# Reordering the TensorE start-up sequence around the first norm's sum and the first modulation products

A Trainium2 kernel in raw Bass, reviewed for correctness before it was run.

## The reference

~~~python
import math
import jax, jax.numpy as jnp
from jax import lax
import numpy as np
D_MODEL = 1024
BATCH = 1
SEQ = 256
DEPTH = 2
GRID_W = 64
CTX_LEN = 256
N_MOD = 9
D_FF = 2816
EPS = 1e-6
ROPE_BASE = 10000.0
RET_WIDTH = D_MODEL // 2
RET_HEADS = 4
RET_HEAD_DIM = RET_WIDTH // RET_HEADS
RET_CHUNK = 128
S5_WIDTH = D_MODEL - RET_WIDTH
S5_GROUP = 16
S5_GROUPS = S5_WIDTH // S5_GROUP
S5_STATE = 64
S5_DT_MIN = 0.001
S5_DT_MAX = 0.1
AB_IN_WIDTH = 4 * RET_WIDTH + S5_WIDTH
NA_HEADS = 16
NA_HEAD_DIM = D_MODEL // NA_HEADS
NA_KH_MAX = 8
NA_KW = 16
NA_QBLOCK_W = 16
NA_KSPAN_W = 2 * NA_KW
NEG_INF = -1e30
kernel_name = "hybrid_retention_s5_natten_macaron_dit"
def rms_norm(x, g):
    xf = x.astype(jnp.float32)
    y = xf * lax.rsqrt(jnp.mean(xf * xf, axis=-1, keepdims=True) + EPS)
    return (y * g.astype(jnp.float32)).astype(x.dtype)
def modulate(x, g, shift, scale):
    return rms_norm(x, g) * (1 + scale) + shift
def swiglu(h, w1, w2):
    a, b = jnp.split(h @ w1, 2, axis=-1)
    return (jax.nn.silu(a) * b) @ w2
def axial_rope(x, row, col):
    dh = x.shape[-1]
    half = dh // 2
    quarter = half // 2
    inv = ROPE_BASE ** (-jnp.arange(0, half, 2, dtype=jnp.float32) / half)
    def rot(xp, pos):
        ang = pos.astype(jnp.float32)[:, None] * inv[None, :]
        cos = jnp.cos(ang)[None, :, None, :].astype(x.dtype)
        sin = jnp.sin(ang)[None, :, None, :].astype(x.dtype)
        x1, x2 = xp[..., :quarter], xp[..., quarter:]
        return jnp.concatenate([x1 * cos - x2 * sin, x2 * cos + x1 * sin], axis=-1)
    return jnp.concatenate([rot(x[..., :half], row), rot(x[..., half:], col)], axis=-1)
def retention_scan(q, k, v, log_gamma, s0):
    B, H, L, dk = q.shape
    dv = v.shape[-1]
    C = RET_CHUNK
    N = L // C
    qc = q.reshape(B, H, N, C, dk)
    kc = k.reshape(B, H, N, C, dk)
    vc = v.reshape(B, H, N, C, dv)
    pos = jnp.arange(C, dtype=jnp.float32)
    lg = log_gamma[:, None]
    diff = pos[:, None] - pos[None, :]
    dmask = jnp.where(diff >= 0, jnp.exp(lg[:, :, None] * jnp.maximum(diff, 0.0)), 0.0)
    inner = jnp.einsum('bhnid,bhnjd->bhnij', qc, kc) * dmask[None, :, None]
    o_inner = jnp.einsum('bhnij,bhnje->bhnie', inner, vc)
    k_w = jnp.exp(lg * (C - 1 - pos))
    kv = jnp.einsum('bhnjd,bhnje->nbhde', kc * k_w[None, :, None, :, None], vc)
    chunk_decay = jnp.exp(log_gamma * C)[None, :, None, None]
    def step(s, kv_n):
        return chunk_decay * s + kv_n, s
    s_final, s_prev = lax.scan(step, s0, kv)
    q_w = jnp.exp(lg * (pos + 1.0))
    o_cross = jnp.einsum('bhnid,nbhde->bhnie', qc * q_w[None, :, None, :, None], s_prev)
    return (o_inner + o_cross).reshape(B, H, L, dv), s_final
def retention_mixer(q_l, k_l, v_l, g_l, q_c, k_c, v_c, g_c, decay_logit, row, col, need_ctx):
    def heads(t):
        return t.reshape(t.shape[0], t.shape[1], RET_HEADS, RET_HEAD_DIM)
    def tr(t):
        return jnp.swapaxes(t, 1, 2).astype(jnp.float32)
    kscale = RET_HEAD_DIM ** -0.5
    ql = tr(axial_rope(heads(q_l), row, col))
    kl = tr(axial_rope(heads(k_l), row, col) * kscale)
    vl = tr(heads(v_l))
    qc = tr(heads(q_c))
    kc = tr(heads(k_c) * kscale)
    vc = tr(heads(v_c))
    log_gamma = jax.nn.log_sigmoid(decay_logit.astype(jnp.float32))
    s0 = jnp.zeros((q_l.shape[0], RET_HEADS, RET_HEAD_DIM, RET_HEAD_DIM), jnp.float32)
    def flip(t):
        return jnp.flip(t, axis=2)
    oc_f, sc_f = retention_scan(qc, kc, vc, log_gamma[0], s0)
    oc_b, sc_b = retention_scan(flip(qc), flip(kc), flip(vc), log_gamma[1], s0)
    ol_f, _ = retention_scan(ql, kl, vl, log_gamma[0], sc_f)
    ol_b, _ = retention_scan(flip(ql), flip(kl), flip(vl), log_gamma[1], sc_b)
    def finish(o, g):
        o = o * lax.rsqrt(jnp.mean(o * o, axis=-1, keepdims=True) + EPS)
        Bo, Ho, Lo, do = o.shape
        o = jnp.swapaxes(o, 1, 2).reshape(Bo, Lo, Ho * do)
        return (o * jax.nn.silu(g.astype(jnp.float32))).astype(g.dtype)
    y_l = finish(ol_f + flip(ol_b), g_l)
    y_c = finish(oc_f + flip(oc_b), g_c) if need_ctx else None
    return y_l, y_c
def _ssm_combine(e1, e2):
    a1, b1 = e1
    a2, b2 = e2
    return a1 * a2, a2 * b1 + b2
def ssm_scan(lam_bar, bu):
    a = jnp.broadcast_to(lam_bar, bu.shape)
    _, xs = lax.associative_scan(_ssm_combine, (a, bu), axis=1)
    return xs
def s5_mixer(u_lat, u_ctx, lam_re, lam_im, log_dt, b_re, b_im, c_re, c_im, d_skip, glu_w, glu_b, need_ctx):
    B, L, _ = u_lat.shape
    Lc = u_ctx.shape[1]
    ul = u_lat.astype(jnp.float32).reshape(B, L, S5_GROUPS, S5_GROUP)
    uc = u_ctx.astype(jnp.float32).reshape(B, Lc, S5_GROUPS, S5_GROUP)
    dsk = d_skip.astype(jnp.float32).reshape(S5_GROUPS, S5_GROUP)
    ys_l = dsk * ul
    ys_c = dsk * uc
    for direction in range(2):
        lam = lax.complex(jnp.minimum(lam_re[direction].astype(jnp.float32), -1e-4),
                          lam_im[direction].astype(jnp.float32))
        dt = jnp.exp(log_dt[direction].astype(jnp.float32))[:, None]
        lam_bar = jnp.exp(lam * dt)
        b_bar = ((lam_bar - 1.0) / lam)[..., None] * lax.complex(
            b_re[direction].astype(jnp.float32), b_im[direction].astype(jnp.float32))
        c_mat = lax.complex(c_re[direction].astype(jnp.float32), c_im[direction].astype(jnp.float32))
        if direction == 0:
            order = lambda t: t
        else:
            order = lambda t: jnp.flip(t, axis=1)
        bu_c = jnp.einsum('gpk,blgk->blgp', b_bar, order(uc).astype(jnp.complex64))
        x_c = ssm_scan(lam_bar, bu_c)
        bu_l = jnp.einsum('gpk,blgk->blgp', b_bar, order(ul).astype(jnp.complex64))
        bu_l = bu_l.at[:, 0].add(lam_bar * x_c[:, -1])
        x_l = ssm_scan(lam_bar, bu_l)
        ys_l = ys_l + order(jnp.einsum('gkp,blgp->blgk', c_mat, x_l).real)
        if need_ctx:
            ys_c = ys_c + order(jnp.einsum('gkp,blgp->blgk', c_mat, x_c).real)
    def glu(y, Ly):
        y = jax.nn.gelu(y.reshape(B, Ly, S5_WIDTH))
        y = y * jax.nn.sigmoid(y @ glu_w.astype(jnp.float32) + glu_b.astype(jnp.float32))
        return y.astype(u_lat.dtype)
    y_l = glu(ys_l, L)
    y_c = glu(ys_c, Lc) if need_ctx else None
    return y_l, y_c
def ab_mixer(h_lat, h_ctx, w_in, w_out, decay_logit, lam_re, lam_im, log_dt, b_re, b_im,
             c_re, c_im, d_skip, glu_w, glu_b, row, col, need_ctx):
    cuts = [RET_WIDTH, 2 * RET_WIDTH, 3 * RET_WIDTH, 4 * RET_WIDTH]
    ql, kl, vl, gl, ul = jnp.split(h_lat @ w_in, cuts, axis=-1)
    qc, kc, vc, gc, uc = jnp.split(h_ctx @ w_in, cuts, axis=-1)
    r_l, r_c = retention_mixer(ql, kl, vl, gl, qc, kc, vc, gc, decay_logit, row, col, need_ctx)
    s_l, s_c = s5_mixer(ul, uc, lam_re, lam_im, log_dt, b_re, b_im, c_re, c_im, d_skip, glu_w, glu_b, need_ctx)
    y_l = jnp.concatenate([r_l, s_l], axis=-1) @ w_out
    y_c = (jnp.concatenate([r_c, s_c], axis=-1) @ w_out) if need_ctx else None
    return y_l, y_c
def na_mixer(h_lat, h_ctx, w_qkv, w_o, rpb, need_ctx):
    B, S, _ = h_lat.shape
    rows = S // GRID_W
    kh = min(NA_KH_MAX, rows)
    H, dh = NA_HEADS, NA_HEAD_DIM
    scale = dh ** -0.5
    q, k, v = jnp.split(h_lat @ w_qkv, 3, axis=-1)
    qc, kc, vc = jnp.split(h_ctx @ w_qkv, 3, axis=-1)
    q_g = q.reshape(B, rows, GRID_W, H, dh) * scale
    k_g = k.reshape(B, rows, GRID_W, H, dh)
    v_g = v.reshape(B, rows, GRID_W, H, dh)
    k_c = kc.reshape(B, -1, H, dh)
    v_c = vc.reshape(B, -1, H, dh)
    n_cb = GRID_W // NA_QBLOCK_W
    row_start = jnp.clip(jnp.arange(rows) - kh // 2, 0, rows - kh)
    qcol = np.arange(GRID_W).reshape(n_cb, NA_QBLOCK_W)
    kcol0 = np.clip(np.arange(n_cb) * NA_QBLOCK_W - NA_KW // 2, 0, GRID_W - NA_KSPAN_W)
    kcol = kcol0[:, None] + np.arange(NA_KSPAN_W)
    wstart = np.clip(qcol - NA_KW // 2, 0, GRID_W - NA_KW)
    kc3 = kcol[:, None, :]
    col_valid = jnp.asarray((kc3 >= wstart[..., None]) & (kc3 < wstart[..., None] + NA_KW))
    col_rel = np.clip(kc3 - qcol[..., None], -(NA_KW - 1), NA_KW - 1) + NA_KW - 1
    bias_cols = rpb.astype(jnp.float32)[:, :, col_rel]
    n_loc = kh * NA_KSPAN_W
    def row_block(args):
        r, r0, q_r = args
        k_rows = lax.dynamic_slice_in_dim(k_g, r0, kh, axis=1)
        v_rows = lax.dynamic_slice_in_dim(v_g, r0, kh, axis=1)
        k_blk = k_rows[:, :, kcol]
        v_blk = v_rows[:, :, kcol]
        qb = q_r.reshape(B, n_cb, NA_QBLOCK_W, H, dh)
        s_loc = jnp.einsum('bjqhd,bijlhd->bhjqil', qb, k_blk).astype(jnp.float32)
        rel_r = r0 + jnp.arange(kh) - r + NA_KH_MAX - 1
        bias = jnp.moveaxis(bias_cols[:, rel_r], 1, 3)
        s_loc = jnp.where(col_valid[:, :, None, :], s_loc + bias, NEG_INF)
        s_ctx = jnp.einsum('bjqhd,bkhd->bhjqk', qb, k_c).astype(jnp.float32)
        s = jnp.concatenate([s_loc.reshape(B, H, n_cb, NA_QBLOCK_W, n_loc), s_ctx], axis=-1)
        p = jax.nn.softmax(s, axis=-1).astype(v_g.dtype)
        p_loc = p[..., :n_loc].reshape(B, H, n_cb, NA_QBLOCK_W, kh, NA_KSPAN_W)
        p_ctx = p[..., n_loc:]
        o = (jnp.einsum('bhjqil,bijlhd->bjqhd', p_loc, v_blk)
             + jnp.einsum('bhjqk,bkhd->bjqhd', p_ctx, v_c))
        return o.reshape(B, GRID_W, H * dh)
    o = lax.map(row_block, (jnp.arange(rows), row_start, jnp.moveaxis(q_g, 1, 0)))
    y_l = jnp.moveaxis(o, 0, 1).reshape(B, S, H * dh) @ w_o
    y_c = None
    if need_ctx:
        q_cc = qc.reshape(B, -1, H, dh) * scale
        s = jnp.einsum('bqhd,bkhd->bhqk', q_cc, k_c).astype(jnp.float32)
        p = jax.nn.softmax(s, axis=-1).astype(v_c.dtype)
        oc = jnp.einsum('bhqk,bkhd->bqhd', p, v_c)
        y_c = oc.reshape(B, -1, H * dh) @ w_o
    return y_l, y_c
def setup_inputs(seed: int = 0) -> dict:
    key = jax.random.key(seed)
    ks = jax.random.split(key, 32)
    n_even = (DEPTH + 1) // 2
    n_odd = DEPTH // 2
    nrm = jax.random.normal
    D, F = D_MODEL, D_FF
    x = nrm(ks[0], (BATCH, SEQ, D), jnp.float32)
    c = nrm(ks[1], (BATCH, D), jnp.float32)
    ctx = nrm(ks[2], (BATCH, CTX_LEN, D), jnp.float32)
    c_ctx = nrm(ks[3], (D,), jnp.float32)
    w_mod = nrm(ks[4], (DEPTH, D, N_MOD * D), jnp.float32) * (0.5 * D ** -0.5)
    b_mod = nrm(ks[5], (DEPTH, N_MOD * D), jnp.float32) * 0.02
    norm_g = 1.0 + 0.02 * nrm(ks[6], (DEPTH, 3, D), jnp.float32)
    ffn_w1 = nrm(ks[7], (DEPTH, 2, D, 2 * F), jnp.float32) * D ** -0.5
    ffn_w2 = nrm(ks[8], (DEPTH, 2, F, D), jnp.float32) * F ** -0.5
    w_in_ab = nrm(ks[9], (n_even, D, AB_IN_WIDTH), jnp.float32) * D ** -0.5
    w_out_ab = nrm(ks[10], (n_even, D, D), jnp.float32) * D ** -0.5
    base_logit = jnp.log(2.0 ** (5.0 + jnp.arange(RET_HEADS, dtype=jnp.float32)) - 1.0)
    ret_decay_logit = base_logit + 0.01 * nrm(ks[11], (n_even, 2, RET_HEADS), jnp.float32)
    gp = (n_even, 2, S5_GROUPS, S5_STATE)
    s5_lam_re = -0.5 + 0.01 * nrm(ks[12], gp, jnp.float32)
    s5_lam_im = math.pi * jnp.arange(S5_STATE, dtype=jnp.float32) + 0.01 * nrm(ks[13], gp, jnp.float32)
    s5_log_dt = jax.random.uniform(ks[14], (n_even, 2, S5_GROUPS), jnp.float32,
                                   math.log(S5_DT_MIN), math.log(S5_DT_MAX))
    bsh = (n_even, 2, S5_GROUPS, S5_STATE, S5_GROUP)
    s5_b_re = nrm(ks[15], bsh, jnp.float32) * (2 * S5_GROUP) ** -0.5
    s5_b_im = nrm(ks[16], bsh, jnp.float32) * (2 * S5_GROUP) ** -0.5
    csh = (n_even, 2, S5_GROUPS, S5_GROUP, S5_STATE)
    s5_c_re = nrm(ks[17], csh, jnp.float32) * (2 * S5_STATE) ** -0.5
    s5_c_im = nrm(ks[18], csh, jnp.float32) * (2 * S5_STATE) ** -0.5
    s5_d = nrm(ks[19], (n_even, S5_WIDTH), jnp.float32)
    s5_glu_w = nrm(ks[20], (n_even, S5_WIDTH, S5_WIDTH), jnp.float32) * S5_WIDTH ** -0.5
    s5_glu_b = 0.02 * nrm(ks[21], (n_even, S5_WIDTH), jnp.float32)
    na_w_qkv = nrm(ks[22], (n_odd, D, 3 * D), jnp.float32) * D ** -0.5
    na_w_o = nrm(ks[23], (n_odd, D, D), jnp.float32) * D ** -0.5
    na_rpb = 0.02 * nrm(ks[24], (n_odd, NA_HEADS, 2 * NA_KH_MAX - 1, 2 * NA_KW - 1), jnp.float32)
    final_g = 1.0 + 0.02 * nrm(ks[25], (D,), jnp.float32)
    return {"x": x, "c": c, "ctx": ctx, "c_ctx": c_ctx, "w_mod": w_mod, "b_mod": b_mod,
            "norm_g": norm_g, "ffn_w1": ffn_w1, "ffn_w2": ffn_w2, "w_in_ab": w_in_ab,
            "w_out_ab": w_out_ab, "ret_decay_logit": ret_decay_logit, "s5_lam_re": s5_lam_re,
            "s5_lam_im": s5_lam_im, "s5_log_dt": s5_log_dt, "s5_b_re": s5_b_re, "s5_b_im": s5_b_im,
            "s5_c_re": s5_c_re, "s5_c_im": s5_c_im, "s5_d": s5_d, "s5_glu_w": s5_glu_w,
            "s5_glu_b": s5_glu_b, "na_w_qkv": na_w_qkv, "na_w_o": na_w_o, "na_rpb": na_rpb,
            "final_g": final_g}
def reference(x, c, ctx, c_ctx, w_mod, b_mod, norm_g, ffn_w1, ffn_w2, w_in_ab, w_out_ab,
              ret_decay_logit, s5_lam_re, s5_lam_im, s5_log_dt, s5_b_re, s5_b_im, s5_c_re, s5_c_im,
              s5_d, s5_glu_w, s5_glu_b, na_w_qkv, na_w_o, na_rpb, final_g):
    S = x.shape[1]
    t = jnp.arange(S)
    row = t // GRID_W
    col = t % GRID_W
    h = x
    hc = ctx
    sc = jax.nn.silu(c)
    scc = jax.nn.silu(c_ctx)
    for layer in range(DEPTH):
        last = layer == DEPTH - 1
        i = layer // 2
        ml = jnp.split((sc @ w_mod[layer] + b_mod[layer])[:, None, :], N_MOD, axis=-1)
        mc = jnp.split((scc @ w_mod[layer] + b_mod[layer])[None, None, :], N_MOD, axis=-1)
        h = h + 0.5 * ml[2] * swiglu(modulate(h, norm_g[layer, 0], ml[0], ml[1]), ffn_w1[layer, 0], ffn_w2[layer, 0])
        hc = hc + 0.5 * mc[2] * swiglu(modulate(hc, norm_g[layer, 0], mc[0], mc[1]), ffn_w1[layer, 0], ffn_w2[layer, 0])
        a_l = modulate(h, norm_g[layer, 1], ml[3], ml[4])
        a_c = modulate(hc, norm_g[layer, 1], mc[3], mc[4])
        if layer % 2 == 0:
            y_l, y_c = ab_mixer(a_l, a_c, w_in_ab[i], w_out_ab[i], ret_decay_logit[i], s5_lam_re[i],
                                s5_lam_im[i], s5_log_dt[i], s5_b_re[i], s5_b_im[i], s5_c_re[i], s5_c_im[i],
                                s5_d[i], s5_glu_w[i], s5_glu_b[i], row, col, not last)
        else:
            y_l, y_c = na_mixer(a_l, a_c, na_w_qkv[i], na_w_o[i], na_rpb[i], not last)
        h = h + ml[5] * y_l
        h = h + 0.5 * ml[8] * swiglu(modulate(h, norm_g[layer, 2], ml[6], ml[7]), ffn_w1[layer, 1], ffn_w2[layer, 1])
        if not last:
            hc = hc + mc[5] * y_c
            hc = hc + 0.5 * mc[8] * swiglu(modulate(hc, norm_g[layer, 2], mc[6], mc[7]), ffn_w1[layer, 1], ffn_w2[layer, 1])
    return rms_norm(h, final_g)
_drawn_inputs = setup_inputs
def setup_inputs(seed=0):
    import zlib
    import numpy as np
    out = dict(_drawn_inputs(seed))
    spreads = {}
    factors = {'norm_g': 6.636,
     's5_lam_re': 64.0,
     's5_lam_im': 52.712,
     's5_log_dt': 58.992,
     's5_b_re': 64.0,
     's5_b_im': 64.0,
     's5_c_re': 64.0,
     's5_c_im': 64.0,
     's5_glu_b': 32.244,
     'na_rpb': 188.625,
     'final_g': 22.93}
    for name, (base, spread) in spreads.items():
        noise = np.random.default_rng([zlib.crc32(name.encode()), seed]).standard_normal(out[name].shape)
        drawn = base * np.exp(spread * noise) if base else spread * noise
        out[name] = __import__('jax').numpy.asarray(drawn.astype(out[name].dtype))
    for name, factor in factors.items():
        out[name] = (out[name] * factor).astype(out[name].dtype)
    return out
~~~

## The kernel before

This version passed the check below.

Parts that the change does not touch are left out, as marked.

~~~python
from contextlib import ExitStack
import numpy as np
import concourse.bass as bass
from concourse import mybir
F32 = mybir.dt.float32
F32R = mybir.dt.float32r
ALU = mybir.AluOpType
ACT = mybir.ActivationFunctionType
AX = mybir.AxisListType
P = 128
D = 1024
KT = D // P
NCTX = 256
NLAT = 256
T = NCTX + NLAT
HALVES = ((0, 0, NCTX), (1, NCTX, T))
FF = 2816
BLOCKS = (12, 10)
N_MOD = 9
GRID_W = 64
NH = 16
RELH, RELW = 15, 31
UNITS = 2 * NH
EPS = 1e-6
SUB = 512
SUBS = N_MOD * D // SUB
SUB_OPS = 2 * KT
FIRST_SUBS = 4
SEGMENTS = (
# ... lines 30 to 36 left out
BASE, SIZE, ORDER = {}, {}, []
# ... lines 38 to 42 left out
TILES = _n
H_BASE = {}
# ... lines 45 to 49 left out
H_END = _n
MOD_BESIDE = {"ffn0.up0": 4, "ffn0.down0": 10, "ffn0.up1": 14, "ffn1.up0": 19, "ffn1.up1": 25, "ffn2.up0": 30}
XS_D = 262
MAGIC = 1.5 * 2 ** 23
LN2_HI, LN2_LO = 0.693359375, -2.12194440e-4
TWO_PI = float(np.nextafter(np.float32(2 * np.pi), np.float32(0)))
KSCALE = float(P) ** -0.5
STATE = ("lre", "lim", "ldt", "k", "r", "t", "dt", "a", "u", "sin", "shalf", "em1", "rad", "cm1", "cos", "nre",
         "wre", "wim", "x0", "x1", "x2", "l0r", "l0i", "l1r", "l1i", "l2r", "l2i", "l3r", "l3i", "l4r", "l4i")
C_IDENT, C_SWAP, C_COS, C_SIN, C_STEP, C_WINDOW = 0, 128, 256, 512, 768, 1024
C_END = 1088
# ... lines 61 to 85 left out
def program(nc, i, out, dbg=None, stop=None):
    with ExitStack() as ctx:
        def sem(name):
            return ctx.enter_context(nc.semaphore(name))
        def sbuf(name, shape, dt=F32, scope=ctx):
            return scope.enter_context(nc.sbuf_tensor(name, shape, dt))
# ... lines 92 to 121 left out
        ps_all = ctx.enter_context(nc.psum_tensor("ps_all", [P, 4, 512], F32))
        ps = [ps_all[:, 2 * n:2 * n + 2] for n in range(2)]
        bank = [ctx.enter_context(nc.psum_tensor(f"bank{n}", [P, 512], F32)) for n in range(4)]
# ... lines 125 to 217 left out
        NORM_OF = (0, 2, 3, 5)
# ... lines 219 to 236 left out
        def halves(t0):
            return [x for x in HALVES if x[1] >= t0]
        def col(norm, which):
            return (norm // 3) * N_MOD * KT + (3 * (norm % 3) + which) * KT
        NORM_BESIDE = {"ffn0.down1": 1, "ab_out": 2, "ffn1.down1": 3, "ffn2.down1": 4, "na_out": 5, "ffn3.down1": 6}
        def norm_first(norm):
            return 0 if norm == 0 else (KT - 1 if "down" in last_h_tile(norm) else KT - 2)
        def last_h_tile(norm):
            return {1: "ffn0.down1", 2: "ab_out", 3: "ffn1.down1", 4: "ffn2.down1", 5: "na_out", 6: "ffn3.down1"}[norm]
        start_row = normed[0:2, :, :]
        vt = sq[:].rearrange("p s (n j) -> p s n j", n=4)
# ... lines 248 to 413 left out
        def _(act):
# ... lines 415 to 449 left out
            def down(segment):
# ... lines 451 to 472 left out
                else:
                    for t in range(tiles):
                        step(t, t % 2, t == 0)
            def norm(k_norm):
                t0 = NORM_T0[k_norm]
                for k in range(norm_first(k_norm), KT):
# ... lines 479 to 503 left out
            def mixer0():
                S, R = s5_sem, ret_sem
                norm(1)
                for j in range(2):
                    split_hi(BASE["s5_in"] + j + 1, 2048, 1 - j)
# ... lines 509 to 618 left out
            def mixer1():
                N = na_sem
                norm(4)
                for segment in ("na_q", "na_k", "na_v"):
                    for j in range(4):
# ... lines 624 to 672 left out
            for f in range(4):
# ... lines 674 to 677 left out
                if not runs(f"ffn{f}"):
                    break
                norm(NORM_OF[f])
                for b in range(2):
                    up(f"ffn{f}.up{b}")
                    down(f"ffn{f}.down{b}")
            if not stop:
                norm(6)
                for k in range(KT):
                    act.wait_ge(out_turned, k + 1)
# ... lines 688 to 691 left out
        def _(dve):
# ... lines 693 to 746 left out
            def down(segment):
# ... lines 748 to 769 left out
                body(SIZE[segment] // 2 - 1, True)
            def norm(k_norm):
                t0 = NORM_T0[k_norm]
                g = (k_norm // 3) * 24 + (k_norm % 3) * KT
# ... lines 774 to 783 left out
            def mixer0():
                S, R = s5_sem, ret_sem
                norm(1)
                dve.wait_ge(S["rows"], 64)
                nc.vector.tensor_copy(prow[:, 2, :].rearrange("p (g s) -> p g s", g=2),
# ... lines 789 to 1087 left out
            def mixer1():
                N = na_sem
                norm(4)
                b = bias[:].rearrange("p h r c -> p (h r) c")
                window = const[:, C_WINDOW:C_WINDOW + GRID_W].rearrange("p (a c) -> p a c", a=1).broadcast_to([P, 8, GRID_W])
# ... lines 1093 to 1164 left out
            for f in range(4):
# ... lines 1166 to 1169 left out
                if not runs(f"ffn{f}"):
                    break
                norm(NORM_OF[f])
                for b in range(2):
                    up(f"ffn{f}.up{b}")
# ... lines 1175 to 1186 left out
        def _(pool):
            def add_squares(k_norm):
# ... lines 1189 to 1191 left out
                for k in range(1, KT - 1):
# ... lines 1193 to 1195 left out
                    nc.gpsimd.tensor_tensor(sq_acc[:, t0:T], sq[:, 0, t0:T] if k == 1 else sq_acc[:, t0:T],
                                            sq[:, k % 2, t0:T], ALU.add).then_inc(sq_summed, 2 if k == 1 else 1)
            def norm(k_norm):
                t0 = NORM_T0[k_norm]
                add_squares(k_norm)
# ... lines 1201 to 1218 left out
            def mixer0():
                S = s5_sem
                norm(1)
                pool.wait_ge(S["pads"], 1)
                pool.wait_ge(S["tables"], 2)
# ... lines 1224 to 1260 left out
            def mixer1():
                norm(4)
            nc.gpsimd.memset(half_pi[:], float(np.pi / 2)).then_inc(g_split, 2)
            for f in range(4):
# ... lines 1265 to 1268 left out
                if not runs(f"ffn{f}"):
                    break
                norm(NORM_OF[f])
                for b in range(2):
                    up(f"ffn{f}.up{b}")
# ... lines 1274 to 1276 left out
        def _(pe):
# ... lines 1278 to 1323 left out
            def mod_sum(s):
# ... lines 1325 to 1334 left out
                mm.then_inc(mod_summed, 1)
            def norm(k_norm):
                t0 = NORM_T0[k_norm]
                pe.wait_ge(sq_summed, KT * k_norm + KT - 1)
# ... lines 1339 to 1341 left out
            def mixer0():
                S, R = s5_sem, ret_sem
                norm(1)
                pe.wait_ge(S["spread"], 1)
                for n in range(3):
# ... lines 1347 to 1366 left out
                                if ri:
                                    pe.wait_ge(S["c_copied"], d + 1)
                                for q in range(4):
                                    mm = turn(bank[d][:, q * P:(q + 1) * P], crow[:, ri, d, q].rearrange("p a s -> p (a s)"))
                                mm.then_inc(S["c_turned"], 1)
                def turn_w(pair, slot):
                    pe.wait_ge(S["w"], pair + 1)
                    if not early(pair, 1):
                        pe.wait_ge(S["vt"], pair)
                    for n in range(4):
                        mm = turn(bank[0][:, n * P:(n + 1) * P],
                                  wb[:, slot].rearrange("p d r s c -> p (d r) (s c)")[:, n])
                    mm.then_inc(S["turned"], 1)
                def inputs_to_state(pair, slot):
                    pe.wait_ge(S["vt"], pair + 1)
                    if not early(pair, 2):
                        pe.wait_ge(S["rot"], pair - 1)
                    u = us[:, bass.ds(pair, 1), :].rearrange("p a j -> p (a j)")
                    v = bank[1 + slot]
                    for n in range(4):
                        mm = pe.matmul(v[:, n * P:(n + 1) * P], vt[:, slot, n, :], u, start=True, stop=True)
                    mm.then_inc(S["v"], 1)
                def kernel_products(pair, slot):
                    pe.wait_ge(S["cre"], pair + 1)
                    pe.wait_ge(S["cim"], pair + 1)
                    if not early(pair, 1):
                        pe.wait_ge(S["k"], pair)
                    for s in range(4):
                        wide = 0 if s < 2 else 1
                        for d, ri in ((wide, 0), (1 - wide, 0), (1 - wide, 1), (wide, 1)):
                            lhs = wb[:, slot, d, ri, 3 if d == 0 else 0, :]
                            at = 3 - s if d == 0 else 8 + 4 - s
                            a, b = (0, 4) if d == wide else ((s, 4) if d == 0 else (0, s + 1))
                            mm = pe.matmul(ps_sum[32 * s:32 * s + 32, 32 * a:32 * b], lhs,
                                           cp[:, slot, ri, at + a:at + b, :].rearrange("p n c -> p (n c)"),
                                           start=(d == wide and ri == 0), stop=(d == wide and ri == 1))
                    mm.then_inc(S["kmm"], 1)
                def outputs(pair, slot, q, m):
                    pe.wait_ge(S["k"], pair + 1)
                    pe.wait_ge(S["x"], pair + 1)
                    u = us[:, bass.ds(pair, 1), :].rearrange("p a j -> p (a j)")
                    o = ps_all[:, bass.ds(m, 1), q * P:(q + 1) * P].rearrange("p a j -> p (a j)")
                    pe.matmul(o, kt[:, slot, :], u, start=True, stop=False)
                    for d in range(2):
                        for ri in range(2):
                            lhs = cp[:, slot, ri, 4 + 4 * d:8 + 4 * d, :].rearrange("p n c -> p (n c)")
                            x = xs[:, slot, XS_D * d + 130 * ri:XS_D * d + 130 * ri + 130].rearrange("p (b j) -> p b j", b=2)[:, :, d:d + 64]
                            mm = pe.matmul(o, lhs, x, start=False, stop=(d == 1 and ri == 1))
                    mm.then_inc(S["y"], 1)
                def pair_body(it, q, more=True):
                    pair, slot = 4 * it + q, q % 2
                    kernel_products(pair, slot)
                    if q:
                        outputs(pair - 1, 1 - slot, q - 1, it)
                    elif not early(it, 1):
                        outputs(pair - 1, 1, 3, it - 1)
                    if more:
                        turn_w(pair + 1, 1 - slot)
                        inputs_to_state(pair + 1, 1 - slot)
                pe.wait_ge(S["pads"], 1)
                for j in (4, 5):
                    pe.wait_ge(ps_free[j % 2], (BASE["ret_in"] + j) // 2 + 1)
                pe.wait_ge(R["rope"], 8)
                turn_w(0, 0)
                inputs_to_state(0, 0)
                for q in range(4):
                    pair_body(0, q)
                with pe.Fori(1, 3) as it:
                    for q in range(4):
                        pair_body(it, q)
                for q in range(4):
                    pair_body(3, q, q < 3)
                outputs(15, 1, 3, 3)
                pe.wait_ge(S["gelu"], 4)
                for j in (6, 7):
                    pair_tile("ret_in", j, 8, 0)
                for n in (6, 7):
                    pe.wait_ge(ps_free[n % 2], (BASE["ret_in"] + n) // 2 + 1)
                def head_scores(hd):
                    if hd:
                        pe.wait_ge(R["p"], hd)
                    qh, kh = qk[:, hd, :], qk[:, 4 + hd, :]
                    for t in range(2):
                        pe.matmul(bank[t][:], kh[:, t * P:(t + 1) * P], qh, start=True, stop=True)
                    for t in range(2):
                        mm = pe.matmul(bank[2][:, t * 256:(t + 1) * 256], kh[:, (2 + t) * P:(3 + t) * P], qh[:, 256:512],
                                       start=True, stop=True)
                    mm.then_inc(R["s"], 1)
                def head_sum(hd):
                    pe.wait_ge(R["osq"], hd + 1)
                    pe.matmul(ps_all[:, hd, :], ones[:], sq[:, hd % 2, :], start=True, stop=True).then_inc(R["sum"], 1)
                head_scores(0)
                for hd in range(4):
                    pe.wait_ge(R["p"], hd + 1)
                    if hd < 3:
                        head_scores(hd + 1)
                    if hd:
                        pe.wait_ge(R["kept"], hd)
                    for t in (0, 2, 3, 1):
                        b = 0 if t < 2 else 256
                        mm = pe.matmul(ps_sum[:, b:512], vtok[:, t, hd * P:(hd + 1) * P], scores[:, t, b:512],
                                       start=(t == 0), stop=(t == 1))
                    mm.then_inc(R["o"], 1)
                    if hd:
                        head_sum(hd - 1)
                head_sum(3)
                pe.wait_ge(R["ln"], 4)
                pe.wait_ge(R["y_split"], 1)
                for j in range(2):
                    pair_tile("glu", j, 4, 4)
                for j in range(4):
                    pair_tile("ab_out", j, 8, 0, lambda k: pe.wait_ge(R["mix"], k + 1) if j == 0 else None)
            def pair_tile(segment, j, K, at, before=None, t0=0, lat=False):
                n, slot = BASE[segment] + j, j % 2
                pe.wait_ge(lo_ready, n + 1)
                pe.wait_ge(ps_free[slot], n // 2)
                w = [x[:, slot, 0:K * 256].rearrange("p (k m f) -> p k m f", k=K, m=2) for x in (w_hi, w_lo)]
                for k in range(K):
                    if before:
                        before(k)
                    for m in range(2):
                        mm = three(ps[slot][:, m, t0:T], [x[:, k, m] for x in w],
                                   (a_hi[:, at + k, t0:T], a_lo[:, at + k, t0:T]), k == 0, k == K - 1)
                mm.then_inc(pe_done, 1)
            def value_tile(segment, j):
                n, slot = BASE[segment] + j, j % 2
                pe.wait_ge(lo_ready, n + 1)
                pe.wait_ge(ps_free[slot], n // 2)
                w = [x[:, slot].rearrange("p (k f) -> p k f", k=KT) for x in (w_hi, w_lo)]
                for t in range(4):
                    o = ps[slot][:, t // 2, (t % 2) * 256:(t % 2) * 256 + 256]
                    for k in range(KT):
                        mm = three(o, [x[:, k, t * P:(t + 1) * P] for x in (a_hi, a_lo)], [x[:, k] for x in w],
                                   k == 0, k == KT - 1)
                mm.then_inc(pe_done, 1)
            def mixer1():
                N = na_sem
                norm(4)
                for j in range(4):
                    pair_tile("na_q", j, 8, 0, lambda k: pe.wait_ge(a_ready, 4 * KT + k + 1) if j == 0 else None, NCTX)
                for j in range(4):
                    pair_tile("na_k", j, 8, 0)
                for j in range(4):
                    value_tile("na_v", j)
                for slot in range(2):
                    pe.wait_ge(ps_free[slot], (BASE["na_out"] + slot) // 2)
                def scores_of(it, x):
                    it, x, u, s, _, tile = unit(it, x)
                    if not early(u, 2):
                        pe.wait_ge(N["exp"], u - 1)
                    at = slice(64 * (x // 2 % 2), 64 * (x // 2 % 2) + 64)
                    pe.matmul(ps[0][:, s, :],
                              q_t[at, bass.ds(tile, 1), s * P:(s + 1) * P].rearrange("p a t -> p (a t)"),
                              k_t[at, bass.ds(tile, 1), :].rearrange("p a t -> p (a t)"),
                              start=True, stop=True).then_inc(N["s"], 1)
                def turn_probs(it, x):
                    it, x, u, s, _, _ = unit(it, x)
                    pe.wait_ge(N["diag"], u + 1)
                    for t in range(4):
                        mm = pe.matmul(ps[1][:, s, t * P:(t + 1) * P], prob[:, s, t * P:(t + 1) * P], diag[:, s, :],
                                       start=True, stop=True)
                    mm.then_inc(N["turned"], 1)
                def outputs_of(it, x):
                    it, x, u, s, head, tile = unit(it, x)
                    pe.wait_ge(N["copied"], u + 1)
                    if x % 4 == 0 and not early(tile, 2):
                        pe.wait_ge(N["mix"], tile - 1)
                    half = 64 * (x // 2 % 2)
                    for t in range(4):
                        mm = pe.matmul(bank[x // 4][half:half + 64, s * P:(s + 1) * P],
                                       v_tok[:, t, bass.ds(64 * head, 64)], prob_t[:, s, t * P:(t + 1) * P],
                                       start=(t == 0), stop=(t == 3))
                    mm.then_inc(N["o"], 1)
                def prologue():
                    scores_of(0, 0)
                    scores_of(0, 1)
                    turn_probs(0, 0)
                def step(it, x, more):
                    if more:
                        scores_of(it, x + 2)
                    outputs_of(it, x)
                    if more or x == 6:
                        turn_probs(it, x + 1)
                attention(nc.tensor, prologue, step)
                for j in range(4):
                    pair_tile("na_out", j, 8, 0, lambda k: pe.wait_ge(N["mix"], k + 1) if j == 0 else None, NCTX)
            pe.wait_ge(const_in, 16)
            pe.wait_ge(rows_in, 16 * 7)
            turn(bank[2][:, 0:128], rows[:, 0, :])
            turn(bank[2][:, 128:220], rows[0:92, 1, :], 92).then_inc(rows_turned, 1)
            pe.wait_ge(tokens_in, 32)
            for k in range(KT):
                if k >= 2:
                    pe.wait_ge(token_copied, k - 1)
                for t in range(4):
                    mm = turn(bank[k % 2][:, t * P:(t + 1) * P], tokens[:, t, k * P:(k + 1) * P])
                mm.then_inc(token_turned, 1)
            pe.wait_ge(set_done, 2)
            pe.wait_ge(rows_copied, 2)
            mod_sum(0)
            norm(0)
            def product(s):
                pe.wait_ge(start_in[s - 1], 32)
                for k in range(KT):
                    mm = pe.matmul(bank[s - 2][0:2, :], cond[:, k, :], start_raw[:, s, k, :], start=(k == 0), stop=(k == KT - 1))
                mm.then_inc(start_product, 1)
            def turn_product(s):
                pe.wait_ge(start_copied, s - 1)
                pe.wait_ge(mod_ready, s)
                for m in range(4):
                    mm = turn(ps_mod[:, 2 * m:2 * m + 2], start_row[:, s - 2, m * P:(m + 1) * P], 2)
                mm.then_inc(mod_summed, 1)
            product(2)
            mod_sum(1)
            product(3)
            turn_product(2)
            turn_product(3)
            for f in range(4):
                if f == 1 and runs("mix0"):
                    mixer0()
                if f == 3 and runs("mix1"):
                    mixer1()
                if not runs(f"ffn{f}"):
                    break
                if f:
                    norm(NORM_OF[f])
                for b in range(2):
                    up(f"ffn{f}.up{b}", b == 0)
                    down(f"ffn{f}.down{b}")
            if not stop:
                norm(6)
                for k in range(KT):
                    pe.wait_ge(final_ready, k + 1)
                    if k >= 2:
                        pe.wait_ge(out_copied, k - 1)
                    for t in range(2):
                        mm = turn(bank[k % 2][:, t * P:(t + 1) * P], scaled[:, k % 2, NCTX + t * P:NCTX + (t + 1) * P])
                    mm.then_inc(out_turned, 1)
INPUTS = ("x", "c", "ctx", "c_ctx", "w_mod", "b_mod", "norm_g", "ffn_w1", "ffn_w2", "w_in_ab", "w_out_ab",
          "ret_decay_logit", "s5_lam_re", "s5_lam_im", "s5_log_dt", "s5_b_re", "s5_b_im", "s5_c_re", "s5_c_im",
          "s5_d", "s5_glu_w", "s5_glu_b", "na_w_qkv", "na_w_o", "na_rpb", "final_g")
def kernel(**inputs):
    import concourse.bacc as bacc
    from concourse.bass_utils import run_bass_kernel_spmd
    nc = bacc.Bacc("TRN2", target_bir_lowering=False, num_devices=1)
    arrays = {f"in_{n}": np.ascontiguousarray(inputs[n]) for n in INPUTS}
    arrays["in_const"] = shape_constants()
    arrays["in_lags"] = shape_lags()
    aps = {n[3:]: nc.dram_tensor(n, a.shape, F32, kind="ExternalInput").ap() for n, a in arrays.items()}
    out = nc.dram_tensor("out", (1, NLAT, D), F32, kind="ExternalOutput").ap()
    program(nc, aps, out)
    return run_bass_kernel_spmd(nc, [arrays], core_ids=[0]).results[0]["out"]
~~~

## The change

At start-up TensorE transposes the tokens, sums the first modulation pieces, multiplies `cond` with the raw `w_mod` columns of pieces 2 and 3, and sums the squares for norm 0. That sum waits for ScalarE and GpSimd to finish the squares, while the weights of piece 2 may already be on chip. The change issues `product(2)` before `norm(0)`, so that its eight matmuls fill the wait. The remaining order of sums, products and turns is kept.

~~~diff
--- before.py
+++ after.py
@@ -1563,9 +1563,8 @@
                 mm.then_inc(token_turned, 1)
             pe.wait_ge(set_done, 2)
             pe.wait_ge(rows_copied, 2)
             mod_sum(0)
-            norm(0)
             def product(s):
                 pe.wait_ge(start_in[s - 1], 32)
                 for k in range(KT):
                     mm = pe.matmul(bank[s - 2][0:2, :], cond[:, k, :], start_raw[:, s, k, :], start=(k == 0), stop=(k == KT - 1))
@@ -1576,8 +1575,9 @@
                 for m in range(4):
                     mm = turn(ps_mod[:, 2 * m:2 * m + 2], start_row[:, s - 2, m * P:(m + 1) * P], 2)
                 mm.then_inc(mod_summed, 1)
             product(2)
+            norm(0)
             mod_sum(1)
             product(3)
             turn_product(2)
             turn_product(3)
~~~

## The check

The check is the build for the chip, then a run in the instruction-level simulator with its race detector on. The run must end, and the outputs must be finite and agree with the reference within bounds. The ways it can end:

A. it passes
B. a data race: two accesses to the same memory (SBUF, PSUM or DRAM) that nothing orders, a PSUM bank conflict among them
C. a semaphore race: a wait that different increments can meet, or an increment or clear that is not ordered with a wait and can change what the wait sees
D. deadlock or hang: instructions wait on each other for ever, whether the build finds the cycle, the simulator stops, or the run times out
E. NaN or inf turns up in an output or on the way
F. wrong values: finite, but they differ from the reference by more than the check allows
G. a read of memory that was never written or still holds another tile's data, or an access out of bounds
H. the build refuses the kernel: no space, an operand or instruction that the hardware rules do not allow, or a check of the builder such as low-precision accumulation
I. the chip stops the program with an error

## The review, before the run

**Least trusted place: `bank[0]` between the token transposes and `product(2)`.**

The token loop writes `bank[k % 2]` for k = 0..7 and waits `pe.wait_ge(token_copied, k - 1)` from k = 2 on. The last wait, at k = 7, is for 6. It proves that k = 0..5 have been copied out. Token 6 in `bank[0]` and token 7 in `bank[1]` may still be read by the copying engine when the loop ends.

`product(2)` writes `bank[s - 2][0:2, :]`, which is `bank[0]`, with `start=True`. Its only own wait is `pe.wait_ge(start_in[s - 1], 32)`, a DMA count for the weights. Nothing in `product` names `token_copied`; the missing value is 7 for `bank[0]`.

Before the change, `norm(0)` stood in front. Its wait is `pe.wait_ge(sq_summed, KT * k_norm + KT - 1)`, which is 7. GpSimd runs k = 1..6 with increments 2,1,1,1,1,1, so 7 means squares 0..6 are added. Square 6 needs token 6 in `h`, which needs the copy out of `bank[0]`. That chain was an unstated guard, and `product(2)` now runs ahead of it.

The waits still in front are `set_done` 2, `rows_copied` 2 and those inside `mod_sum(0)`. The first two concern constants and the row transposes in `bank[2]`, which precede the tokens. `mod_sum(0)` should wait for the `SUB_OPS` partial products of piece 0, whose code is not shown. It would cover token 6 only if that piece's work comes after the copy of token 6: on the engine that copies the tokens, or behind a wait that covers that copy.

GpSimd's visible start-up is a memset, so VectorE probably does the partial products. ScalarE copies the final transposes (`act.wait_ge(out_turned, k + 1)`) and plausibly copies the tokens too. In that case, unless VectorE waits for the copy, no edge runs from the token 6 copy to `product(2)`. The move also pays most when piece 0 finishes before the squares, which suggests the modulation work does not queue behind the tokens.

An unordered TensorE write against a read of the same bank and partitions 0..1 is a race. The Trainium skill's "PSUM — Partial Sum Buffer" page says hardware does not arbitrate such accesses. Using only two partitions does not help, because the copy reads all 128.

**Checked and found safe**
- `product(3)` on `bank[1]`: it still follows `norm(0)`, so its protection is unchanged.
- Deadlock: `product(2)` waits only on a DMA count. The old order needed the squares before any product, so the squares cannot depend on `start_product`. `turn_product` still comes after both products.
- `mod_summed`: 1 from each `mod_sum` and each `turn_product`, in the order 0, 1, 2, 3 as before.
- `start_product`: 1 then 2, as before; the first merely arrives earlier.
- `ps_sum`: the mixers use it beside `bank[0]`, `bank[1]` and `bank[2]`, so it appears to be `bank[3]`, apart from the product's accumulation group.
- `start_row` aliases `normed[0:2]`. It may now be filled earlier, but the writes of `normed` by norm 0 should still come after the modulation is ready.
- `cond`: the partial products of piece 0 should already need it, and `rows_copied` is still waited on.
- Shapes: `cond[:, k, :]` gives two output rows by 512 fp32 columns, exactly one bank. Start and stop flags are unchanged.
- Numerics: the same operations on the same operands, so only ordering can change a value.

The way to a pass is a hidden edge through `mod_sum(0)`: token copies on VectorE ahead of piece 0, or piece 0 behind a wait that covers them. Otherwise `product(2)` needs `pe.wait_ge(token_copied, KT - 1)`.

Chances: A 33%, B 59%, C 2%, D 2%, E 1%, F 1%, G 1%, H 0.5%, I 0.5%.

Forecast: B.

## The result

The version failed with a data race.

~~~text
PsumBankConflict: PSUM bank conflict (core 0): PE WRITE(bank0) and the earlier Activation READ(bank0) both use PSUM bank 4, partitions 0-31, and nothing orders them: the earlier instruction is Activation instruction #9 and engine PE is only synchronized with Activation instructions through #8. Two engines may not access one 2048-byte PSUM bank within the same 32-partition quadrant at the same time, reads included and whether or not their bytes overlap (here partitions 0-127 on Activation and 0-1 on PE): the bank is one single-ported RAM per partition and the hardware does not arbitrate. On trn2 the NEFF runs to completion and NRT reports TRAINIUM_NC_ERROR_TYPE_PSUM_COLLISION (NRT_EXEC_COMPLETED_WITH_ERR, code 1004), a colliding read can return corrupted data and a colliding Activation or DVE write is mostly dropped; measured for every pairing of a PE write, an Activation read or write and a DVE read or write in one block, clean across quadrants and across banks. Order the two with a semaphore wait, or put them on different banks. (neuron-cc's scheduler fences such pairs, in a pass concourse does not run; Tile serializes the accesses to each PSUM bank.)
Prior Instruction I-1194 : ACT Activation wait:S[token_turned]>=7 out=[dt.float32@h_set+3072:[[4096, 128], [1, 512]]] in=[dt.float32@bank0_set:[[512, 128], [1, 512]], 0, 1, 0] func=ActivationFunctionType.Copy  update:S[token_copied]++1
Current Instruction I-7151 :  PE Matmult wait:S[start_in2]>=32 out=[dt.float32@bank0_set:[[512, 2], [1, 512]]] in=[dt.float32@start_raw_set+8192:[[16384, 128], [1, 512]], dt.float32@cond_set:[[16, 128], [1, 2]]] start_tensor_calc=True stop_tensor_calc=False tile_size=(128, 32) tile_position=(0, 0) 
~~~

## The repair

A later version passed the same check. Against the failing version:

~~~diff
--- before.py
+++ after.py
@@ -1569,18 +1569,19 @@
                 for k in range(KT):
                     mm = pe.matmul(bank[s - 2][0:2, :], cond[:, k, :], start_raw[:, s, k, :], start=(k == 0), stop=(k == KT - 1))
                 mm.then_inc(start_product, 1)
             def turn_product(s):
                 pe.wait_ge(start_copied, s - 1)
                 pe.wait_ge(mod_ready, s)
                 for m in range(4):
                     mm = turn(ps_mod[:, 2 * m:2 * m + 2], start_row[:, s - 2, m * P:(m + 1) * P], 2)
                 mm.then_inc(mod_summed, 1)
+            pe.wait_ge(token_copied, KT)
             product(2)
             norm(0)
             mod_sum(1)
             product(3)
             turn_product(2)
             turn_product(3)
             for f in range(4):
                 if f == 1 and runs("mix0"):
                     mixer0()
~~~

## Why

**Cause.** The change moves `product(2)` in front of `norm(0)`. `product(2)` writes `bank[s - 2][0:2, :]`, which is `bank[0]`, and waits only for its weights: `pe.wait_ge(start_in[s - 1], 32)`. The last earlier user of `bank[0]` in the printed code is the token loop, which ends without proving that this bank has been read out.

**The count.** The loop runs k = 0..7 on `bank[k % 2]`, so `bank[0]` takes k = 0, 2, 4 and 6. From k = 2 on it waits `pe.wait_ge(token_copied, k - 1)`. At k = 7 that is a wait for 6, which covers the copies of k = 0..5. Nothing in the loop waits for copies 6 and 7, and copy 6 reads `bank[0]`.

**The message.** The prior instruction waits `S[token_turned]>=7`. The loop increments `token_turned` once per k, so this is the copy of k = 6. Its output `h_set+3072`, in rows of 4096 with 512 columns per token block, is 6 × 512 and agrees. It updates `S[token_copied]++1`.

The current instruction reads `start_raw_set+8192` with a row of 16384. That is 2 × 8 × 512, so s = 2 and k = 0, the first matmul of `product(2)`. Its only printed wait is `S[start_in2]>=32`.

PSUM bank 4 is `bank[0]`: `ps_all` fills four banks ahead of it. The matmul writes partitions 0-1 and the copy reads 0-127, so both touch quadrant 0-31. PE is known to be behind Activation #8 only, and the copy is #9.

**What the old order supplied.** The version before passed with the same products, so some wait inside `norm(0)` ordered the copy before `product(2)`. The likely chain is `pe.wait_ge(sq_summed, KT * k_norm + KT - 1)`: token 6 is copied, squared and added before the sum. The lines that compute the squares, and three lines of this `norm`, are left out. Which wait carried the edge is therefore an inference.

`mod_sum(0)` still stands in front of `product(2)`. The message shows that none of its waits, nor `set_done` or `rows_copied`, reaches Activation #9.

**The repair.** The one line that cures the fault is `pe.wait_ge(token_copied, KT)`, placed just before `product(2)`. KT is 8, and the increment sits on the copy itself, so when the wait passes the read of k = 6 has finished, and that of k = 7 too. This is a real order between reader and writer; it does more than silence the check. The run passed with `product(2)` still ahead of `norm(0)`, so the reordering itself was not the fault, only the lost edge.

The other lines of that hunk are unchanged context. A wait for 7 should be enough for `bank[0]` if all copies run in order on ScalarE (not run); 8 covers `bank[1]` as well.

**Not settled.** The message does not show whether the two accesses would overlap in time in a given run. No timing is shown either, so whether the move gains anything, with or without the wait, is unknown.

## On a chip

Yes, if the two accesses overlap or swap: the Trainium skill's "PSUM — Partial Sum Buffer" page measured a TensorE write beside a ScalarE read of one bank and quadrant as `PSUM_COLLISION`, with status 1004 and wrong data in the read. By the code, a `product(2)` that got ahead of the copy entirely would put product values into partitions 0-1 of token block 6 in `h`. Whether the timing on a chip brings them together is not shown.

## The review in hindsight

The review was right in letter, bank, instruction pair and kind of repair. The deciding step was counting the last loop wait: "The last wait, at k = 7, is for 6. It proves that k = 0..5 have been copied out." It then set this against the only wait in `product`, a DMA count, and asked what the moved `norm(0)` had been guarding. The wait it proposed, `pe.wait_ge(token_copied, KT - 1)`, is one lower than the one that ran; that lower value is not run.

It left one way to a pass open, through `mod_sum(0)`, whose waits are not printed. The tool closed it: ScalarE makes the copy, and PE is synchronized only through #8.

One step is looser than it reads: "which is 7. GpSimd runs k = 1..6 with increments 2,1,1,1,1,1, so 7 means squares 0..6 are added." The waits grow by KT = 8 per norm, while these adds give 7, so an eighth increment must exist outside the printed adds. Without its place, the value 7 alone does not prove which squares are in. The forecast did not depend on this.

## What to carry to other kernels

When a block of waits and work is moved past another, list what its waits proved for the code that followed, including for banks that the moved block never mentions. A double-buffer loop that waits `k - 1` leaves its last two buffers unproved at exit, so the next user of either needs an ordering edge that covers that buffer's last copy, such as its own wait for the final count. Check PSUM by bank and quadrant: a two-partition write by one engine conflicts with an unordered full-height read of the same bank by another.
